# A change to a kernel

A Trainium2 kernel in Tile for eight cores. Each change is traced through the code before it is run; then its result is given, and at the end why.

## The inputs

From the reference program:

~~~python
D_MODEL = 1024
BATCH = 1
SEQ = 1024
DEPTH = 1
POOL_WIDTH = D_MODEL // 2
POOL_WINDOWS = (2, 4, 8, 16)
N_POOL_GROUPS = len(POOL_WINDOWS)
POOL_GROUP = POOL_WIDTH // N_POOL_GROUPS
SSD_HEAD_DIM = 64
SSD_INNER = D_MODEL
SSD_HEADS = SSD_INNER // SSD_HEAD_DIM
SSD_GROUPS = 2
SSD_HPG = SSD_HEADS // SSD_GROUPS
SSD_STATE = 128
CONV_WIDTH = 4
CHUNK = 128
CONV_CH = SSD_INNER + 2 * SSD_GROUPS * SSD_STATE
MIX_WIDTH = POOL_WIDTH + SSD_INNER
OFF_POOL = 0
OFF_Z = OFF_POOL + POOL_WIDTH
OFF_XBC = OFF_Z + SSD_INNER
OFF_DT = OFF_XBC + CONV_CH
IN_WIDTH = OFF_DT + SSD_HEADS
D_FF = 4 * D_MODEL
N_MOD = 6
EPS = 1e-5
kernel_name = "hybrid_pool_ssd_adaln_block"
_drawn_inputs = setup_float32
def setup_float32(seed: int = 0) -> dict:
    key = jax.random.key(0)
    ks = jax.random.split(key, 20)
    f32 = jnp.float32
    L = DEPTH
    x = jax.random.normal(ks[0], (BATCH, SEQ, D_MODEL), f32)
    c = jax.random.normal(ks[1], (BATCH, D_MODEL), f32)
    w_ada = jax.random.normal(ks[2], (L, D_MODEL, N_MOD * D_MODEL), f32) * D_MODEL ** -0.5
    b_ada = jax.random.normal(ks[3], (L, N_MOD * D_MODEL), f32) * 0.02
    g_mix = 1.0 + 0.02 * jax.random.normal(ks[4], (L, D_MODEL), f32)
    w_in = jax.random.normal(ks[5], (L, D_MODEL, IN_WIDTH), f32) * D_MODEL ** -0.5
    conv_w = jax.random.normal(ks[6], (L, CONV_WIDTH, CONV_CH), f32) * CONV_WIDTH ** -0.5
    conv_b = jax.random.normal(ks[7], (L, CONV_CH), f32) * 0.02
    dt0 = jnp.exp(jax.random.uniform(ks[8], (L, SSD_HEADS), f32, np.log(1e-3), np.log(1e-1)))
    dt_bias = dt0 + jnp.log(-jnp.expm1(-dt0))
    a_log = jnp.log(jax.random.uniform(ks[9], (L, SSD_HEADS), f32, 1.0, 16.0))
    d_skip = 1.0 + 0.1 * jax.random.normal(ks[10], (L, SSD_HEADS), f32)
    g_ssd = 1.0 + 0.02 * jax.random.normal(ks[11], (L, SSD_INNER), f32)
    w_pool = jax.random.normal(ks[12], (L, N_POOL_GROUPS, POOL_GROUP, POOL_GROUP), f32) * POOL_GROUP ** -0.5
    pool_scale = 1.0 + 0.1 * jax.random.normal(ks[13], (L, POOL_WIDTH), f32)
    w_out = jax.random.normal(ks[14], (L, MIX_WIDTH, D_MODEL), f32) * MIX_WIDTH ** -0.5
    g_mlp = 1.0 + 0.02 * jax.random.normal(ks[15], (L, D_MODEL), f32)
    w_up = jax.random.normal(ks[16], (L, D_MODEL, D_FF), f32) * D_MODEL ** -0.5
    w_down = jax.random.normal(ks[17], (L, D_FF, D_MODEL), f32) * D_FF ** -0.5
    g_final = 1.0 + 0.02 * jax.random.normal(ks[18], (D_MODEL,), f32)
    return {"x": x, "c": c, "w_ada": w_ada, "b_ada": b_ada, "g_mix": g_mix, "w_in": w_in,
            "conv_w": conv_w, "conv_b": conv_b, "dt_bias": dt_bias, "a_log": a_log,
            "d_skip": d_skip, "g_ssd": g_ssd, "w_pool": w_pool, "pool_scale": pool_scale,
            "w_out": w_out, "g_mlp": g_mlp, "w_up": w_up, "w_down": w_down, "g_final": g_final}
def setup_float32(seed=0):
    import zlib
    import numpy as np
    out = dict(_drawn_inputs(seed))
    spreads = {}
    factors = {'g_mix': 4.339,
     'conv_b': 6.597,
     'd_skip': 200.0,
     'g_ssd': 18.032,
     'g_mlp': 11.399,
     'g_final': 23.919,
     'pool_scale': 2.974}
    for name, (base, spread) in spreads.items():
        noise = np.random.default_rng([zlib.crc32(name.encode()), seed]).standard_normal(out[name].shape)
        drawn = base * np.exp(spread * noise) if base else spread * noise
        out[name] = __import__('jax').numpy.asarray(drawn.astype(out[name].dtype))
    for name, factor in factors.items():
        out[name] = (out[name] * factor).astype(out[name].dtype)
    return out
def setup_inputs():
    return {k: jnp.asarray(v).astype(jnp.bfloat16) for k, v in setup_float32(0).items()}
~~~

## The kernel

This version passes the check below. Parts that the changes do not touch are left out, as marked.

~~~python
import numpy as np
import ml_dtypes
import concourse.bass as bass
import concourse.tile as tile
from concourse import mybir
from concourse.libnrt import (
    PhysicalAddress,
    get_dma_mask_from_physical,
    logical_to_physical_core_id,
)
F32 = mybir.dt.float32
BF = mybir.dt.bfloat16
ALU = mybir.AluOpType
ACTF = mybir.ActivationFunctionType
EPS = 1e-5
GROUPS = [list(range(8))]
OFF_Z, OFF_XBC, OFF_DT = 512, 1536, 3072
HAL = 16
SYNC = mybir.DependencyInfo(mybir.DependencyClass.Sync, mybir.DependencyReason.DATA)
NEG = -1.0e30
def input_shard_spec():
    return {
        "w_ada": (None, ("core_a", "core_b", "hbm"), None),
        "c": (None, ("core_a", "core_b", "hbm")),
        "w_up": (None, None, ("core_b", "hbm")),
        "w_down": (None, ("core_b", "hbm"), None),
    }
def _tables():
    tab = np.zeros((8, 128, 80), np.float32)
    for c in range(8):
        tab[c, :, 0] = 0.0 if c == 0 else 1.0
        for g, w in enumerate((2, 4, 8, 16)):
            for l in range(16):
                tab[c, :, 1 + g * 16 + l] = w / min(l + 1, w) if c == 0 else 1.0
        for j in range(8):
            for i in range(8):
                tab[c, i, 65 + j] = 1.0 if j < i < c else 0.0
            tab[c, 8, 65 + j] = 0.0 if j < c else NEG
    return tab
def _phys(arm, rank):
    node = arm.logical - arm.logical % 8
    return logical_to_physical_core_id(node + rank, arm.node_id_4, trn_type="TRN2")
def kernel(tc, ins, outs):
    nc = tc.nc
    V, S, T, G, P = nc.vector, nc.scalar, nc.tensor, nc.gpsimd, nc.sync
    ident_d = nc.inline_tensor(np.eye(128).astype(ml_dtypes.bfloat16), name="c_ident")
    ident32_d = nc.inline_tensor(np.eye(128, dtype=np.float32), name="c_ident32")
    tri = np.triu(np.ones((128, 128), np.float32))
    triu_d = nc.inline_tensor(tri, name="c_triu")
    masktab = np.where(tri > 0, 0.0, NEG).astype(ml_dtypes.bfloat16)
    mask_d = nc.inline_tensor(masktab, name="c_mask")
    selp = np.zeros((96, 16), np.float32)
    for k in range(96):
        if k % 32 < 16:
            selp[k, k % 32] = 1.0
    sel_d = nc.inline_tensor(selp.astype(ml_dtypes.bfloat16), name="c_selp")
    tab_d = nc.inline_tensor(_tables(), name="c_tab")
    from contextlib import ExitStack
    with ExitStack() as es:
        pool = es.enter_context(tc.sbuf_pool(name="sb", bufs=1))
        psp = es.enter_context(tc.psum_pool(name="ps", bufs=8))
        def sb(shape, dt, name, tag=None):
            return pool.tile(shape, dt, name=name, tag=tag or name)
        def ps(shape, dt, name):
            return psp.tile(shape, dt, name=name, tag="ps")
        modr1 = sb([128, 8, 16], F32, "modr1")
# ... lines 67 to 72 left out
        ROWS = ((0, 72), (72, 128))
        prt_in = [
            [sb([128, 8, b - a], BF, f"prt_in{w}{i}") for i in range(3)] for w, (a, b) in enumerate(ROWS)
        ]
        fin = [nc.dram_tensor(f"fin{w}", [8, b - a, 1024], BF) for w, (a, b) in enumerate(ROWS)]
# ... lines 78 to 91 left out
        def hold(load, dep):
            tc.add_manual_dep(load.ins, dep.ins.name, SYNC, reason="keep the DMA engines free")
# ... lines 94 to 102 left out
        P.dma_start(out=c_sb[:], in_=ins["c"].rearrange("o p -> p o"))
# ... lines 104 to 107 left out
        P.dma_start(out=x_sb[:], in_=ins["x"][0][bass.ds(pid * 128, 128), :])
        xh_sb = sb([16, 1024], BF, "xh_sb")
        hoff = ((pid + 7) % 8) * 128 + 112
        P.dma_start(out=xh_sb[:], in_=ins["x"][0][bass.ds(hoff, 16), :])
        ident = sb([128, 128], BF, "ident")
        S.dma_start(out=ident[:], in_=ident_d[:])
        ba = sb([48, 128], BF, "ba")
        S.dma_start(out=ba[:], in_=ins["b_ada"][0].rearrange("(a b) -> a b", a=48))
        wi_b = sb([128, 8, 256], BF, "wi_b")
        P.dma_start(out=wi_b[:, 0:3, :], in_=w_in[:, 0:3, OFF_XBC + 1024 : OFF_XBC + 1280])
        tab = sb([128, 80], F32, "tab")
        P.dma_start(out=tab[:], in_=tab_d[bass.ds(pid, 1), :, :].rearrange("o p c -> (o p) c"))
        wi_d = sb([128, 8, 16], BF, "wi_d")
        P.dma_start(out=wi_d[:], in_=w_in[:, :, OFF_DT:3088])
        wi_x = sb([128, 8, 1024], BF, "wi_x")
        ones = sb([128, 128], BF, "ones")
# ... lines 124 to 130 left out
        vecs = sb([5, 1536], BF, "vecs")
        gmix = sb([1, 1024], BF, "gmix", tag="upw")
        dvec = sb([128, 3, 16], BF, "dvec")
        G.dma_start(out=vecs[1:5, :], in_=ins["conv_w"][0])
        G.dma_start(out=vecs[0:1, :], in_=ins["conv_b"][0:1, :])
        G.dma_start(out=gmix[:], in_=ins["g_mix"][0:1, :])
        G.dma_start(out=dvec[:, 0, :], in_=ins["dt_bias"][0:1, :].partition_broadcast(128))
        G.dma_start(out=dvec[:, 1, :], in_=ins["a_log"][0:1, :].partition_broadcast(128))
        vec3 = sb([3, 1536], BF, "vec3", tag="MT")
        V.memset(vec3[:, 1024:1536], 0.0)
        pwm = ps([128, 4, 128], F32, "pwm")
        def keep_busy(n):
            for _ in range(n):
                T.matmul(pwm[:], lhsT=wrm[:, 0:128], rhs=wrm[:, 0:128].unsqueeze(1).to_broadcast([128, 4, 128]), start=True, stop=True)
        keep_busy(7)
        eps = sb([128, 1], F32, "eps")
        V.memset(eps[:], EPS)
        cz = sb([128, 1], BF, "cz")
        cd = sb([128, 1], F32, "cd")
        V.tensor_scalar_add(cd[:], ce[:], 1.0)
        cr = sb([128, 1], F32, "cr")
        V.reciprocal(cr[:], cd[:])
        V.tensor_mul(cz[:], c_sb[:], cr[:])
        pm1 = ps([128, 16], F32, "pm1")
        for j in range(16):
            pm1_last = T.matmul(
                pm1[:, j : j + 1], lhsT=wa1[:, j * 128 : j * 128 + 128], rhs=cz[:], start=True, stop=True
            )
            if j == 7:
                keep_busy(1)
        keep_busy(4)
        ms1 = sb([128, 16], F32, "ms1", tag="ms2")
        V.tensor_copy(ms1[:], pm1[:])
        sq = sb([128, 1024], BF, "sq")
        ssx = sb([128, 1], F32, "ssx")
        ssx2 = sb([128, 1], F32, "ssx2")
        S.activation(sq[:, 0:640], x_sb[:, 0:640], ACTF.Square, accum_out=ssx[:])
        V.tensor_tensor_reduce(
            sq[:, 640:1024], x_sb[:, 640:1024], x_sb[:, 640:1024], 1.0 / 1024, EPS, ALU.mult, ALU.add, ssx2[:]
        )
        inc = cc.remote_dma_broadcast_einops(
            modr1[:], ms1[:], remote_sem=s_m1, repeat="R p c -> S p R c"
        )
        cc.wait_inc(s_m1, inc, acquire=[modr1[:]])
        wi_c = sb([128, 8, 256], BF, "wi_c")
        wi_p = sb([128, 8, 512], BF, "wi_p")
# ... lines 177 to 179 left out
        for i in range(4):
# ... lines 181 to 184 left out
            if i == 0:
                triu = sb([128, 128], F32, "triu")
                P.dma_start(out=triu[:], in_=triu_d[:])
                selp_sb = sb([96, 16], BF, "selp_sb")
                P.dma_start(out=selp_sb[:], in_=sel_d[:])
        P.dma_start(out=wi_c[:], in_=w_in[:, :, OFF_XBC + 1280 : OFF_XBC + 1536])
        P.dma_start(out=wi_z[:, :, 0:512], in_=w_in[:, :, OFF_Z : OFF_Z + 512])
        P.dma_start(out=dvec[:, 2, :], in_=ins["d_skip"][0:1, :].partition_broadcast(128))
        ident32 = sb([128, 128], F32, "ident32")
        P.dma_start(out=ident32[:], in_=ident32_d[:])
        P.dma_start(out=wi_p[:], in_=w_in[:, :, 0:512])
        wa2 = sb([128, 4096], BF, "wa2")
        P.dma_start(out=wa2[:, 0:2048], in_=w_ada[:, 2048:4096])
        P.dma_start(out=vec3[1:2, 0:1024], in_=ins["g_mlp"][0:1, :])
        P.dma_start(out=vec3[2:3, 0:1024], in_=ins["g_final"][:].unsqueeze(0))
        P.dma_start(out=vec3[0:1, 0:512], in_=ins["pool_scale"][0:1, :])
        P.dma_start(out=vec3[0:1, 512:1536], in_=ins["g_ssd"][0:1, :])
        maskneg = sb([128, 128], BF, "maskneg")
        P.dma_start(out=maskneg[:], in_=mask_d[:])
        def rstd(out, ss, n):
            S.activation(out, ss, ACTF.Ln, scale=1.0 / n, bias=eps[0 : out.shape[0], :])
            S.activation(out, out, ACTF.Exp, scale=-0.5)
        rx = sb([128, 1], F32, "rx")
        S.activation(rx[:], ssx[:], ACTF.Ln, scale=1.0 / 1024, bias=ssx2[:])
        S.activation(rx[:], rx[:], ACTF.Exp, scale=-0.5)
        pxH = ps([128, 8, 16], BF, "pxH")
        for t in range(8):
            T.transpose(pxH[:, t, :], xh_sb[:, t * 128 : t * 128 + 128], ident[0:16, 0:16])
        xhT = sb([128, 8, 16], BF, "xhT")
        V.tensor_copy(xhT[:], pxH[:])
        sqh = sb([128, 8, 16], BF, "sqh")
        V.tensor_mul(sqh[:], xhT[:], xhT[:])
        pv = ps([128, 12, 8], BF, "pv")
        for j in range(12):
            T.transpose(pv[:, j, 0:5], vecs[:, j * 128 : j * 128 + 128], ident[0:5, 0:5])
        for j in range(8):
            T.transpose(pv[:, j, 6:7], gmix[:, j * 128 : j * 128 + 128], ident[0:1, 0:1])
        pba = ps([128, 48], BF, "pba")
        T.transpose(pba[:], ba[:], ident[0:48, 0:48])
        keep_busy(1)
        phs = ps([128, 16], F32, "phs")
        for t in range(8):
            T.matmul(phs[:], lhsT=ones[:], rhs=sqh[:, t, :], start=t == 0, stop=t == 7)
        hw = sb([128, 12, 4], F32, "hw")
        S.mul(hw[:], pv[:, :, 1:5], 0.5)
        xn = sb([128, 1024], BF, "xn")
        V.tensor_scalar(xn[:], x_sb[:], rx[:], None, ALU.mult)
        vg = sb([128, 8], F32, "vg")
        V.tensor_copy(vg[:], pv[:, 0:8, 6])
        baT = sb([128, 48], F32, "baT")
        V.tensor_copy(baT[:], pba[:])
        rh = sb([128, 16], F32, "rh")
        rstd(rh[:], phs[:], 1024)
        pxT = [ps([128, 4, 128], BF, "pxT") for _ in range(2)]
        for t in range(8):
            T.transpose(pxT[t % 2][:, t // 2, :], xn[:, t * 128 : t * 128 + 128], ident[:])
        keep_busy(4)
        diag = sb([128, 12, 4, 128], BF, "diag", tag="diag")
        def mk_diag(j, eng):
            if eng == "g":
                G.tensor_tensor(
                    diag[:, j, :, :], ident[:].unsqueeze(1).to_broadcast([128, 4, 128]),
                    hw[:, j, :].unsqueeze(2).to_broadcast([128, 4, 128]), ALU.mult,
                )
                return
            for k in range(4):
                V.tensor_scalar(diag[:, j, k, :], ident[:], hw[:, j, k : k + 1], None, ALU.mult)
        for j in (8, 9, 0, 1, 2, 3, 4, 5, 6, 7):
            mk_diag(j, "g")
        sel = sb([96, 16, 128], BF, "sel")
        G.tensor_copy(sel[:], selp_sb[:].unsqueeze(2).to_broadcast([96, 16, 128]))
        xT = sb([128, 8, 128], BF, "xT")
        m1 = sb([128, 16], F32, "m1")
        V.tensor_reduce(m1[:], modr1[:].rearrange("p r c -> p c r"), mybir.AxisListType.X, ALU.add)
        V.tensor_add(m1[:], m1[:], baT[:, 0:16])
        sh1 = m1[:, 0:8]
        g1 = sb([128, 8], F32, "g1")
        V.scalar_tensor_tensor(g1[:], m1[:, 8:16], 1.0, vg[:], ALU.add, ALU.mult)
        V.tensor_scalar(rh[:], rh[:], tab[:, 0:1], None, ALU.mult)
        xnhT = sb([128, 8, 16], F32, "xnhT", tag="rr")
        V.tensor_tensor(xnhT[:], xhT[:], rh[:].unsqueeze(1).to_broadcast([128, 8, 16]), ALU.mult)
        uT = sb([128, 8, 144], BF, "uT")
        shm = sb([128, 8], F32, "shm")
        uh = sb([128, 8, 16], F32, "uh")
        def u_tile(t):
            if t % 2 == 0:
                V.tensor_scalar(
                    uT[:, t, 16:144], pxT[0][:, t // 2, :], g1[:, t : t + 1], sh1[:, t : t + 1],
                    ALU.mult, ALU.add,
                )
            else:
                S.activation(
                    uT[:, t, 16:144], pxT[1][:, t // 2, :], ACTF.Identity,
                    bias=sh1[:, t : t + 1], scale=g1[:, t : t + 1],
                )
        V.tensor_scalar(shm[:], sh1[:], tab[:, 0:1], None, ALU.mult)
        V.tensor_tensor(uh[:], xnhT[:], g1[:].unsqueeze(2).to_broadcast([128, 8, 16]), ALU.mult)
        V.tensor_tensor(
            uT[:, :, 0:16], uh[:], shm[:].unsqueeze(2).to_broadcast([128, 8, 16]), ALU.add
        )
        for t in range(8):
            u_tile(t)
        pdt = ps([128, 16], F32, "pdt")
        pb = [ps([128, 132], F32, "pb") for _ in range(2)]
        for t in range(8):
            T.matmul(pdt[:], lhsT=uT[:, t, 16:144], rhs=wi_d[:, t, :], start=t == 0, stop=t == 7)
            for q in range(2):
                T.matmul(
                    pb[q][:], lhsT=wi_b[:, t, q * 128 : q * 128 + 128], rhs=uT[:, t, 12:144],
                    start=t == 0, stop=t == 7,
                )
        ub = sb([128, 12, 132], BF, "ub")
        def chan_proj(w, c0, n, dst, d0, h0, engs):
            for i in range(0, n, 2):
                p = ps([128, 2, 144 - h0], F32, "pcp")
                for q in range(2):
                    for t in range(8):
                        T.matmul(
                            p[:, q, :],
                            lhsT=w[:, t, c0 + (i + q) * 128 : c0 + (i + q) * 128 + 128],
                            rhs=uT[:, t, h0:144],
                            start=t == 0,
                            stop=t == 7,
                        )
                if engs[i // 2] == "v":
                    V.tensor_copy(dst[:, d0 + i : d0 + i + 2, :], p[:])
                else:
                    S.copy(dst[:, d0 + i : d0 + i + 2, :], p[:])
        V.tensor_copy(ub[:, 8, :], pb[0][:])
        S.copy(ub[:, 9, :], pb[1][:])
        dv = sb([128, 3, 16], F32, "dv")
        V.tensor_copy(dv[:, 0:2, :], dvec[:, 0:2, :])
        av = sb([128, 16], F32, "av")
        S.activation(av[:], dv[:, 1, :], ACTF.Exp)
        dtx = sb([128, 16], F32, "dtx")
        V.tensor_add(dtx[:], pdt[:], dv[:, 0, :])
        dab = sb([128, 16], F32, "dab")
        V.scalar_tensor_tensor(dab[:], dtx[:], -1.0, dtx[:], ALU.mult, ALU.max)
# ... lines 323 to 336 left out
        for t in range(8):
            T.transpose(pxr[:, t, :], x_sb[:, t * 128 : t * 128 + 128], ident[:])
        S.copy(xT[:], pxr[:])
        pac = ps([128, 48], F32, "pac")
        T.matmul(pac[:, 0:16], lhsT=triu[:], rhs=da[:], start=True, stop=True)
        T.matmul(pac[:, 16:32], lhsT=ones32[:], rhs=da[:], start=True, stop=True)
        acum = sb([128, 32], F32, "acum")
# ... lines 344 to 357 left out
        def silu_from(p_ap, dst_ap, shape, name, scale=1.0):
            th = pool.tile(shape, F32, name="th_" + name, tag="th", bufs=4)
            S.activation(th[:], p_ap, ACTF.Tanh, scale=scale)
            V.scalar_tensor_tensor(dst_ap, th[:], 1.0, p_ap, ALU.add, ALU.mult)
        def conv_rows(j0, n, p):
            T.matmul(
                p[:], lhsT=ones[0:1, :], rhs=cbh[:, j0 * 128 : (j0 + n) * 128], start=True, stop=False,
                skip_group_check=True,
            )
            for j in range(n):
                for k in range(4):
                    T.matmul(
                        p[:, j * 128 : j * 128 + 128], lhsT=ub[:, j0 + j, 1 + k : 129 + k],
                        rhs=diag[:, j0 + j, k, :], start=False, stop=k == 3, skip_group_check=True,
                    )
# ... lines 373 to 391 left out
        def hb(t16, g):
            return t16[:, g * 8 : g * 8 + 8].unsqueeze(2).to_broadcast([128, 8, 64])
        def h3(t, g):
            return t[:, g * 512 : g * 512 + 512].rearrange("p (r c) -> p r c", c=64)
# ... lines 396 to 418 left out
        def z_proj(g, k0, k1):
            for t in range(k0, k1):
                T.matmul(
                    pz[g][:], lhsT=uT[:, t, 16:144], rhs=wi_z[:, t, g * 512 : g * 512 + 512],
                    start=t == 0, stop=t == 7,
                )
# ... lines 425 to 445 left out
        P.dma_start(out=wpool[:], in_=ins["w_pool"][0].rearrange("g c d -> c g d"))
        P.dma_start(out=wa2[:, 2048:3072], in_=w_ada[:, 4096:5120])
# ... lines 448 to 460 left out
        def z_out(g):
            silu_from(pz[g][:], zs[:, g * 512 : g * 512 + 512], [128, 512], "z", scale=0.5)
# ... lines 463 to 503 left out
        up = sb([128, 4, 144], F32, "up", tag="sf")
        upw = sb([128, 4, 128], F32, "upw", tag="upw")
        for i in (0, 2):
            p = ps([128, 2, 144], F32, "pcp")
            for q in range(2):
                for t in range(8):
                    T.matmul(
                        p[:, q, :], lhsT=wi_p[:, t, (i + q) * 128 : (i + q) * 128 + 128], rhs=uT[:, t, :],
                        start=t == 0, stop=t == 7,
                    )
            S.copy(up[:, i : i + 2, :], p[:])
            for q in range(2):
                S.activation(
                    upw[:, i + q, :], p[:, q, 16:144], ACTF.Copy, scale=float((2, 4, 8, 16)[i + q])
                )
        pact = ps([16, 128], F32, "pact")
        T.matmul(pact[:], lhsT=da[:], rhs=triu[:], start=True, stop=True)
        V.tensor_copy(A3[0:16, :], pact[:])
        r3 = sb([96, 128], F32, "r3")
        V.tensor_tensor(r3[32:48, :], pact[:], A3[0:16, :], ALU.subtract)
        V.tensor_copy(A3[32:48, :], r3[32:48, :])
        V.tensor_tensor(r3[64:80, :], r3[32:48, :], A3[32:48, :], ALU.subtract)
        V.tensor_copy(A3[64:80, :], r3[64:80, :])
        nA3 = sb([96, 128], BF, "nA3")
        V.tensor_scalar_mul(nA3[:], A3[:], -1.0)
        pv3 = ps([128, 12, 4], BF, "pv3")
        for j in range(12):
            T.transpose(pv3[:, j, 0:3], vec3[:, j * 128 : j * 128 + 128], ident[0:3, 0:3])
        vT3 = sb([128, 12, 3], F32, "vT3")
        V.tensor_copy(vT3[:], pv3[:, :, 0:3])
        psw = sb([128, 4], F32, "psw")
        for g in range(4):
            V.tensor_scalar(psw[:, g : g + 1], vT3[:, g, 0:1], 1.0 / (2, 4, 8, 16)[g], None, ALU.mult)
        pv_ = nc.vector.partition_id()
        peer_rank = [
# ... lines 539 to 543 left out
        ymT = sb([128, 12, 128], BF, "ymT", tag="ymT")
        s2 = sb([128, 4, 144], F32, "s2", tag="cbh")
        s4 = sb([128, 4, 144], F32, "s4", tag="ub")
        pT = sb([128, 4, 128], BF, "pT")
        G.tensor_add(s2[:, :, 1:144], up[:, :, 1:144], up[:, :, 0:143])
        G.tensor_add(s4[:, 1:4, 3:144], s2[:, 1:4, 3:144], s2[:, 1:4, 1:142])
        G.tensor_add(s2[:, 2:4, 7:144], s4[:, 2:4, 7:144], s4[:, 2:4, 3:140])
        z_out(1)
        S.preload_act_table_set("natural_log_exp_and_others")
        pyo = [ps([128, 512], F32, "pyo") for _ in range(2)]
        for g in range(2):
            T.matmul(
                pyo[g][:], lhsT=bcT[:, 2 + g, :],
                rhs=st_pr[:, 4 * g : 4 * g + 4, :].rearrange("p a b -> p (a b)"), start=True, stop=True,
            )
            V.tensor_tensor(h3(yoe, g), pyo[g][:].rearrange("p (r c) -> p r c", c=64), hb(ea, g), ALU.mult)
        pm2 = ps([128, 32], F32, "pm2")
        for j in range(32):
            T.matmul(
                pm2[:, j : j + 1], lhsT=wa2[:, j * 128 : j * 128 + 128], rhs=cz[:], start=True, stop=True
            )
        ms2 = sb([128, 32], F32, "ms2")
        ms2_ins = V.tensor_copy(ms2[:], pm2[:])
        inc2 = cc.remote_dma_broadcast_einops(
            modr2[:], ms2[:], remote_sem=s_m2, repeat="R p c -> S p R c"
        )
        cc.wait_inc(s_m2, inc2, acquire=[modr2[:]])
        for i in range(2):
            ld = P.dma_start(out=wu[:, :, 512 * i : 512 * i + 512], in_=w_up[:, :, 512 * i : 512 * i + 512])
            if i == 0:
                hold(ld, ms2_ins)
        P.dma_start(out=wd[:, 0:2, :], in_=w_down[:, 0:2, :])
        G.tensor_add(s4[:, 3, 15:144], s2[:, 3, 15:144], s2[:, 3, 7:136])
        for g, src in enumerate((s2, s4, s2, s4)):
            G.tensor_mul(src[:, g, 16:32], src[:, g, 16:32], tab[:, 1 + 16 * g : 17 + 16 * g])
            G.tensor_tensor(pT[:, g, :], src[:, g, 16:144], upw[:, g, :], ALU.subtract)
        dcy = sb([128, 16, 128], BF, "dcy", tag="dcy")
        MT = sb([128, 16, 128], BF, "MT", tag="MT")
        sc = sb([128, 2, 128], BF, "sc")
        def seg(q):
            pseg = ps([128, 4, 128], F32, "pseg")
            T.matmul(
                pseg[:], lhsT=ident[:], rhs=maskneg[:].unsqueeze(1).to_broadcast([128, 4, 128]),
                start=True, stop=False, skip_group_check=True,
            )
            T.matmul(
                pseg[:], lhsT=nA3[:], rhs=sel[:, 4 * q : 4 * q + 4, :], start=False, stop=False,
                skip_group_check=True,
            )
            for r in range(4):
                T.matmul(
                    pseg[:, r, :], lhsT=sel[:, 4 * q + r, :], rhs=A3[:], start=False, stop=r == 3,
                    skip_group_check=True,
                )
            S.activation(dcy[:, 4 * q : 4 * q + 4, :], pseg[:], ACTF.Exp)
        def mt(q):
            V.tensor_tensor(
                MT[:, 4 * q : 4 * q + 4, :], dcy[:, 4 * q : 4 * q + 4, :],
                sc[:, q // 2, :].unsqueeze(1).to_broadcast([128, 4, 128]), ALU.mult,
            )
        psc = ps([128, 2, 128], F32, "psc")
        seg(0)
        for g in range(2):
            T.matmul(psc[:, g, :], lhsT=bcT[:, g, :], rhs=bcT[:, 2 + g, :], start=True, stop=True)
        S.copy(sc[:], psc[:])
        mt(0)
        seg(1)
        mt(1)
        seg(2)
        mt(2)
        seg(3)
        mt(3)
        pyd = [None, None]
        def ydiag(g):
            sl = slice(g * 512, g * 512 + 512)
            p = pyd[g] = ps([128, 512], F32, "pyd")
            for i, src in enumerate((xsd, yoe)):
                T.matmul(
                    p[:], lhsT=ident[:], rhs=src[:, sl], start=i == 0, stop=False, skip_group_check=True
                )
            for r in range(8):
                T.matmul(
                    p[:, r * 64 : r * 64 + 64], lhsT=MT[:, g * 8 + r, :],
                    rhs=xdt[:, (g * 8 + r) * 64 : (g * 8 + r) * 64 + 64], start=False, stop=True,
                    skip_group_check=True,
                )
        yn = sb([128, 1024], BF, "yn", tag="xn")
# ... lines 631 to 633 left out
        def y_sum(g):
            sl = slice(g * 512, g * 512 + 512)
            V.scalar_tensor_tensor(yt[:, sl], pyd[g][:], 0.5, zs[:, sl], ALU.mult, ALU.mult)
            S.activation(sq[:, sl], yt[:, sl], ACTF.Square, accum_out=ssy[:, g : g + 1])
            rstd(ry[:, g : g + 1], ssy[:, g : g + 1], 512)
        def y_out(g):
            sl = slice(g * 512, g * 512 + 512)
            pyT = ps([128, 4, 128], BF, "pyT")
            for j in range(4):
                T.transpose(pyT[:, j, :], yn[:, g * 512 + j * 128 : g * 512 + j * 128 + 128], ident[:])
            V.tensor_tensor(
                ymT[:, 4 + 4 * g : 8 + 4 * g, :], pyT[:],
                vT3[:, 4 + 4 * g : 8 + 4 * g, 0].unsqueeze(2).to_broadcast([128, 4, 128]), ALU.mult,
            )
        ydiag(0)
        ppl = ps([128, 4, 128], F32, "ppl")
        for g in range(4):
            T.matmul(ppl[:, g, :], lhsT=wpool[:, g, :], rhs=pT[:, g, :], start=True, stop=True)
        ydiag(1)
        y_sum(0)
        V.tensor_tensor(ymT[:, 0:4, :], ppl[:], psw[:].unsqueeze(2).to_broadcast([128, 4, 128]), ALU.mult)
        y_sum(1)
        po = [ps([128, 2, 128], F32, "po") for _ in range(4)]
        for q in range(4):
            T.matmul(
                po[q][:], lhsT=wrm[0:1, 0:128], rhs=wrm[0:1, 0:128].unsqueeze(1).to_broadcast([1, 2, 128]), start=True, stop=False,
                skip_group_check=True,
            )
        def out_proj(q, k0, k1):
            for i in range(2):
                j = 2 * q + i
                for k in range(k0, k1):
                    T.matmul(
                        po[q][:, i, :], lhsT=wo[j // 4][:, k, (j % 4) * 128 : (j % 4) * 128 + 128],
                        rhs=ymT[:, k, :], start=False, stop=k == 11, skip_group_check=True,
                    )
        out_proj(0, 0, 4)
        out_proj(1, 0, 4)
        V.tensor_scalar(yn[:, 0:512], yt[:, 0:512], ry[:, 0:1], None, ALU.mult)
        gfd = sb([128, 8, 128], BF, "gfd", tag="xdt")
        for j in range(8):
            G.tensor_scalar(gfd[:, j, :], ident[:], vT3[:, j, 2:3], None, ALU.mult)
        y_out(0)
        for q in (2, 3):
            out_proj(q, 0, 4)
        V.tensor_scalar(yn[:, 512:1024], yt[:, 512:1024], ry[:, 1:2], None, ALU.mult)
        y_out(1)
        u2 = sb([128, 8, 132], BF, "u2")
# ... lines 682 to 693 left out
        h1 = sb([128, 8, 128], F32, "h1", tag="wa1")
# ... lines 695 to 712 left out
        for i in range(2):
            S.copy(gfb[:, 512 * i : 512 * i + 512], pgf[i][:].rearrange("p a b -> p (a b)"))
        def send(src, cases, local):
            for arm in tc.SwitchCoreId([mybir.EngineType.Pool], n=256):
                me = arm.logical % 8
                for r, dst, sem in cases(me):
# ... lines 719 to 723 left out
                    cc.remote_dma_fused(
                        [
                            bass.RemoteDMATransfer(
                                dma_engine_mask=mask, srcs=[src], dsts=[dst],
                                alu_op=bass.HOSTGEN_ALU_COPY,
                            )
                        ],
                        local_sem=local,
                    )
                cc.wait_inc(local, 16 * len(cases(me)), acquire_for_writing=[src])
        send(u2[:], lambda me: [(me ^ i, u2par[i - 1][:], s_u2[i - 1]) for i in (1, 2, 3)], s_u2l)
        for i in range(3):
            cc.wait_inc(s_u2[i], 16, acquire=[u2par[i][:]])
        fo = sb([128, 8, 128], BF, "fo", tag="xs")
        fp = sb([128, 3, 8, 128], BF, "fp", tag="wo0")
        rr = sb([128, 128], F32, "rr")
        pu = [ps([128, 3, 132], F32, "pu") for _ in range(3)]
        T.matmul(
            pu[0][:], lhsT=wrm[0:1, 0:128], rhs=wrm[0:1, :].unsqueeze(1).to_broadcast([1, 3, 132]), start=True, stop=False,
            skip_group_check=True,
        )
        for k in range(8):
            for m in range(3):
                T.matmul(
                    pu[0][:, m, 0:129], lhsT=wu[:, k, m * 128 : m * 128 + 128], rhs=u2[:, k, 0:129],
                    start=False, stop=k == 7, skip_group_check=True,
                )
        for m in range(3, 8):
# ... lines 752 to 756 left out
            if m == 3:
                pss = ps([128, 128], F32, "pss")
                for j in range(8):
                    T.matmul(pss[:], lhsT=ones[:], rhs=sqb[:, j, :], start=j == 0, stop=j == 7)
                rstd(rr[:], pss[:], 1024)
        inc_rr = cc.remote_dma_broadcast_einops(
            rr_all[:], rr[:], remote_sem=s_rr, repeat="R p c -> S p R c", local_sem=s_rrl
        )
        cc.wait_inc(s_rr, inc_rr, acquire=[rr_all[:]])
# ... lines 766 to 771 left out
        def relu2(p, m0, n, r, dst):
            th = pool.tile([128, 4, 128], F32, name="rl", tag="th", bufs=4)
            t = th[:, 0:n, :]
            V.tensor_tensor(t, p, r.to_broadcast([128, n, 128]), ALU.mult)
            for m in range(n):
                S.activation(t[:, m, :], t[:, m, :], ACTF.Relu, bias=bu[:, m0 + m : m0 + m + 1])
            G.tensor_mul(dst[:, m0 : m0 + n, :], t, t)
        for i in range(3):
            n = min(3, 8 - 3 * i)
            S.copy(bu[:, 3 * i : 3 * i + n], pu[i][:, 0:n, 128])
        for i in range(3):
            n = min(3, 8 - 3 * i)
            relu2(pu[i][:, 0:n, 0:128], 3 * i, n, rr[:].unsqueeze(1), fo)
        for i in range(3):
            for h in range(2):
                p = ps([128, 4, 128], F32, "pup")
                for m in range(4):
                    c0 = (4 * h + m) * 128
                    for k in range(8):
                        T.matmul(
                            p[:, m, :], lhsT=wu[:, k, c0 : c0 + 128], rhs=u2par[i][:, k, 0:128],
                            start=k == 0, stop=k == 7,
                        )
                relu2(p[:], 4 * h, 4, rr_peer[i], fp[:, i, :, :])
                for k in {0: (0, 1), 1: (2, 3), 2: (4, 5), 3: (6, 7)}.get(2 * i + h, ()):
                    V.tensor_mul(wd[:, k, :], wd[:, k, :], gfb[:])
        b0 = ROWS[1][0]
        hl = sb([128, 2, 8, 128 - b0], BF, "hl", tag="dcy")
        S.copy(hl[:, 0, :, :], h1[:, :, b0:128])
        V.tensor_tensor(hl[:, 1, :, :], h1[:, :, b0:128], hl[:, 0, :, :], ALU.subtract)
        cc.wait_inc(
            s_rrl, G.remote_dma_broadcast_local_sem_inc, acquire_for_writing=[rr[:]], block_collective=True
        )
        prt = sb([128, 3, 1024], BF, "prt", tag="wo1")
        h2 = [sb([128, 8, 72], BF, "h2a", tag="xdec"), sb([128, 8, 64], BF, "h2b", tag="xsd")]
        sqf = [sb([128, 8, 72], BF, "sqfa", tag="sqb"), sb([128, 8, 64], BF, "sqfb", tag="xn")]
        G.memset(h2[1][:, :, 56:64], 0.0)
        G.memset(sqf[1][:, :, 56:64], 0.0)
        o = [sb([72, 1024], BF, "oa", tag="h_a"), sb([128, 512], BF, "ob", tag="sq")]
        rf = sb([128, 2], F32, "rf")
        out_r = outs[0][0].rearrange("(r n) c -> r n c", n=128)
        def peer(w, i):
            a, b = ROWS[w]
            n = b - a
            dst = prt[:, i, 8 * a : 8 * b].rearrange("p (j r) -> p j r", r=n)
            for q in range(2):
                p = ps([128, 4, n], F32, "pd")
                for j in range(4):
                    for k in range(8):
                        T.matmul(
                            p[:, j, :], lhsT=wd[:, k, (4 * q + j) * 128 : (4 * q + j) * 128 + 128],
                            rhs=fp[:, i, k, a:b], start=k == 0, stop=k == 7,
                        )
                if q == 1:
                    V.tensor_copy(dst[:, 4:8, :], p[:])
                else:
                    S.copy(dst[:, 0:4, :], p[:])
            send(dst, lambda me: [(me ^ (i + 1), prt_in[w][i][:], s_pt[w][i])], s_ptl[w][i])
            cc.wait_inc(s_pt[w][i], 16, acquire=[prt_in[w][i][:]])
        def own(w):
            a, b = ROWS[w]
            pdo = []
            for q in range(2):
                p = ps([128, 4, b - a], F32, "pdo")
                pdo.append(p)
                if w == 1:
                    T.matmul(
                        p[:], lhsT=ident[:], rhs=prt_in[w][0][:, 4 * q : 4 * q + 4, :], start=True, stop=False,
                        skip_group_check=True,
                    )
                    for i in range(2):
                        T.matmul(
                            p[:], lhsT=ident[:], rhs=hl[:, i, 4 * q : 4 * q + 4, :], start=False, stop=False,
                            skip_group_check=True,
                        )
                for i in range(4):
                    j = 4 * q + i
                    for k in range(8):
                        T.matmul(
                            p[:, i, :], lhsT=wd[:, k, j * 128 : j * 128 + 128], rhs=fo[:, k, a:b],
                            start=False if w else k == 0, stop=not w and k == 7, skip_group_check=w == 1,
                        )
            return pdo
        def add(w, i):
            a, b = ROWS[w]
            V.tensor_add(h1[:, :, a:b], h1[:, :, a:b], prt_in[w][i][:])
        def close(w, pdo):
            a, b = ROWS[w]
            n = b - a
            h_, s_ = h2[w], sqf[w]
            if w == 1:
                for i in (1, 2):
                    for q in range(2):
                        T.matmul(
                            pdo[q][:], lhsT=ident[:], rhs=prt_in[w][i][:, 4 * q : 4 * q + 4, :], start=False,
                            stop=i == 2, skip_group_check=True,
                        )
                V.tensor_copy(h_[:, 0:4, 0:n], pdo[0][:])
                V.tensor_mul(s_[:, 0:4, 0:n], h_[:, 0:4, 0:n], h_[:, 0:4, 0:n])
                S.copy(h_[:, 4:8, 0:n], pdo[1][:])
                S.activation(s_[:, 4:8, 0:n], pdo[1][:], ACTF.Square)
                return
            for q in range(2):
                hq = h1[:, 4 * q : 4 * q + 4, a:b]
                V.tensor_add(hq, pdo[q][:], hq)
            for q in range(2):
# ... lines 878 to 883 left out
        def finish(w):
# ... lines 885 to 917 left out
            V.tensor_scalar(
                o[w][:, c : 2 * c], pO[1][:].rearrange("p a b -> p (a b)"), r_, None, ALU.mult
            )
        def collect(w):
            r0, r1 = ROWS[w]
            engines = [mybir.EngineType.Pool, mybir.EngineType.SP]
            queues = [P, P]
# ... lines 925 to 930 left out
            def srcs(me):
                return [
                    (
                        o[1][64 * h : 64 * h + 56, :] if w else o[0][:, 512 * h : 512 * h + 512],
                        fin[w][me][:, 512 * h : 512 * h + 512],
                    )
                    for h in range(2)
                ]
            for arm in tc.SwitchCoreId(engines, n=256):
                me = arm.logical % 8
                if me == 0:
                    for h, (src, _) in enumerate(srcs(0)):
                        own_queue.dma_start(out=out_r[0, r0:r1, 512 * h : 512 * h + 512], in_=src)
                    for g, (a, b) in enumerate(groups):
                        n = 0
                        for r in range(a, b):
# ... lines 947 to 955 left out
                else:
                    pd = _phys(arm, 0)
                    pa = PhysicalAddress.from_phys(pd)
                    mask = get_dma_mask_from_physical(arm.pa.phys, pd)
                    (g,) = [g for g, (a, b) in enumerate(groups) if a <= me < b]
                    bits = [i for i in range(16) if mask >> i & 1]
                    parts = srcs(me)
                    masks = [sum(1 << i for i in bits[h :: len(parts)]) for h in range(len(parts))]
                    cc.remote_dma_fused(
                        [
                            bass.RemoteDMATransfer(
                                dma_engine_mask=mask, srcs=[src],
                                dsts=[
                                    bass.Dst(dst, rid=arm.pa.rid, pnc=pa.pnc, write_sem=s_fin[w][g].sem)
                                ],
                                alu_op=bass.HOSTGEN_ALU_COPY,
                            )
                            for mask, (src, dst) in zip(masks, parts)
                        ],
                        local_sem=s_finl[w],
                    )
                    cc.wait_inc(s_finl[w], len(bits), acquire_for_writing=[o[w][:]])
        for i in range(3):
            peer(0, i)
        add(0, 0)
        add(0, 1)
        pdo = own(0)
        close(0, pdo)
        peer(1, 0)
        finish(0)
        collect(0)
        peer(1, 1)
        peer(1, 2)
        pdo = own(1)
        close(1, pdo)
        finish(1)
        collect(1)
~~~

## The check

Each version is built for the chip and then run in the instruction-level simulator with its race detector on. The run must end, and the outputs must be finite and agree with the reference within bounds. A version can fail by a data race, a semaphore race, a deadlock, NaN or inf, wrong values, a read of memory that it has not written, or a refusal by the build. The simulator fills memory that was never written with NaN and refuses most reads of bytes that still belong to an earlier tile. Tile gives a tile its slot at its first write; tiles of one tag take their slots in the order in which the code first writes them, while other ready work may be reordered; a deadlock over slots is found when the kernel is built. The race detector takes semaphore waits and drains, with what follows from them, as order. Queue order serves between TensorE's matmuls and transposes, except in the row-tile case below; on another engine it does not order a compute instruction's write after an earlier compute instruction's read, whatever the distance. It also counts as data races, when nothing orders them, two engines on one PSUM bank and 32-partition quadrant, reads included; two matmuls from different row tiles of one tiling mode into one bank and quadrant; and two Pool instructions in which different Q7 cores both read or both write the same 16 partitions, the cores being counted from each operand's start partition. A wait on an engine's compute instruction covers its earlier compute instructions. Most reads of SBUF or PSUM bytes last written under another tensor's name are refused, padding included.

## Change 1, to the kernel above

~~~diff
--- before.py
+++ after.py
@@ -47,8 +47,6 @@
     ident32_d = nc.inline_tensor(np.eye(128, dtype=np.float32), name="c_ident32")
     tri = np.triu(np.ones((128, 128), np.float32))
     triu_d = nc.inline_tensor(tri, name="c_triu")
-    masktab = np.where(tri > 0, 0.0, NEG).astype(ml_dtypes.bfloat16)
-    mask_d = nc.inline_tensor(masktab, name="c_mask")
     selp = np.zeros((96, 16), np.float32)
     for k in range(96):
         if k % 32 < 16:
@@ -158,7 +156,7 @@
             )
             if j == 7:
                 keep_busy(1)
-        keep_busy(4)
+        keep_busy(3)
         ms1 = sb([128, 16], F32, "ms1", tag="ms2")
         V.tensor_copy(ms1[:], pm1[:])
         sq = sb([128, 1024], BF, "sq")
@@ -199,8 +197,6 @@
         P.dma_start(out=vec3[2:3, 0:1024], in_=ins["g_final"][:].unsqueeze(0))
         P.dma_start(out=vec3[0:1, 0:512], in_=ins["pool_scale"][0:1, :])
         P.dma_start(out=vec3[0:1, 512:1536], in_=ins["g_ssd"][0:1, :])
-        maskneg = sb([128, 128], BF, "maskneg")
-        P.dma_start(out=maskneg[:], in_=mask_d[:])
         def rstd(out, ss, n):
             S.activation(out, ss, ACTF.Ln, scale=1.0 / n, bias=eps[0 : out.shape[0], :])
             S.activation(out, out, ACTF.Exp, scale=-0.5)
@@ -221,10 +217,10 @@
             T.transpose(pv[:, j, 6:7], gmix[:, j * 128 : j * 128 + 128], ident[0:1, 0:1])
         pba = ps([128, 48], BF, "pba")
         T.transpose(pba[:], ba[:], ident[0:48, 0:48])
-        keep_busy(1)
         phs = ps([128, 16], F32, "phs")
         for t in range(8):
             T.matmul(phs[:], lhsT=ones[:], rhs=sqh[:, t, :], start=t == 0, stop=t == 7)
+        keep_busy(1)
         hw = sb([128, 12, 4], F32, "hw")
         S.mul(hw[:], pv[:, :, 1:5], 0.5)
         xn = sb([128, 1024], BF, "xn")
@@ -235,6 +231,9 @@
         V.tensor_copy(baT[:], pba[:])
         rh = sb([128, 16], F32, "rh")
         rstd(rh[:], phs[:], 1024)
+        V.tensor_scalar(rh[:], rh[:], tab[:, 0:1], None, ALU.mult)
+        xnhT = sb([128, 8, 16], F32, "xnhT", tag="rr")
+        V.tensor_tensor(xnhT[:], xhT[:], rh[:].unsqueeze(1).to_broadcast([128, 8, 16]), ALU.mult)
         pxT = [ps([128, 4, 128], BF, "pxT") for _ in range(2)]
         for t in range(8):
             T.transpose(pxT[t % 2][:, t // 2, :], xn[:, t * 128 : t * 128 + 128], ident[:])
@@ -260,9 +259,6 @@
         sh1 = m1[:, 0:8]
         g1 = sb([128, 8], F32, "g1")
         V.scalar_tensor_tensor(g1[:], m1[:, 8:16], 1.0, vg[:], ALU.add, ALU.mult)
-        V.tensor_scalar(rh[:], rh[:], tab[:, 0:1], None, ALU.mult)
-        xnhT = sb([128, 8, 16], F32, "xnhT", tag="rr")
-        V.tensor_tensor(xnhT[:], xhT[:], rh[:].unsqueeze(1).to_broadcast([128, 8, 16]), ALU.mult)
         uT = sb([128, 8, 144], BF, "uT")
         shm = sb([128, 8], F32, "shm")
         uh = sb([128, 8, 16], F32, "uh")
@@ -286,12 +282,12 @@
             u_tile(t)
         pdt = ps([128, 16], F32, "pdt")
         pb = [ps([128, 132], F32, "pb") for _ in range(2)]
-        for t in range(8):
-            T.matmul(pdt[:], lhsT=uT[:, t, 16:144], rhs=wi_d[:, t, :], start=t == 0, stop=t == 7)
+        for i, t in enumerate((1, 3, 0, 5, 2, 7, 4, 6)):
+            T.matmul(pdt[:], lhsT=uT[:, t, 16:144], rhs=wi_d[:, t, :], start=i == 0, stop=i == 7)
             for q in range(2):
                 T.matmul(
                     pb[q][:], lhsT=wi_b[:, t, q * 128 : q * 128 + 128], rhs=uT[:, t, 12:144],
-                    start=t == 0, stop=t == 7,
+                    start=i == 0, stop=i == 7,
                 )
         ub = sb([128, 12, 132], BF, "ub")
         def chan_proj(w, c0, n, dst, d0, h0, engs):
@@ -564,6 +560,10 @@
             )
         ms2 = sb([128, 32], F32, "ms2")
         ms2_ins = V.tensor_copy(ms2[:], pm2[:])
+        G.tensor_add(s4[:, 3, 15:144], s2[:, 3, 15:144], s2[:, 3, 7:136])
+        for g, src in enumerate((s2, s4, s2, s4)):
+            G.tensor_mul(src[:, g, 16:32], src[:, g, 16:32], tab[:, 1 + 16 * g : 17 + 16 * g])
+            G.tensor_tensor(pT[:, g, :], src[:, g, 16:144], upw[:, g, :], ALU.subtract)
         inc2 = cc.remote_dma_broadcast_einops(
             modr2[:], ms2[:], remote_sem=s_m2, repeat="R p c -> S p R c"
         )
@@ -573,21 +573,13 @@
             if i == 0:
                 hold(ld, ms2_ins)
         P.dma_start(out=wd[:, 0:2, :], in_=w_down[:, 0:2, :])
-        G.tensor_add(s4[:, 3, 15:144], s2[:, 3, 15:144], s2[:, 3, 7:136])
-        for g, src in enumerate((s2, s4, s2, s4)):
-            G.tensor_mul(src[:, g, 16:32], src[:, g, 16:32], tab[:, 1 + 16 * g : 17 + 16 * g])
-            G.tensor_tensor(pT[:, g, :], src[:, g, 16:144], upw[:, g, :], ALU.subtract)
         dcy = sb([128, 16, 128], BF, "dcy", tag="dcy")
         MT = sb([128, 16, 128], BF, "MT", tag="MT")
         sc = sb([128, 2, 128], BF, "sc")
         def seg(q):
             pseg = ps([128, 4, 128], F32, "pseg")
             T.matmul(
-                pseg[:], lhsT=ident[:], rhs=maskneg[:].unsqueeze(1).to_broadcast([128, 4, 128]),
-                start=True, stop=False, skip_group_check=True,
-            )
-            T.matmul(
-                pseg[:], lhsT=nA3[:], rhs=sel[:, 4 * q : 4 * q + 4, :], start=False, stop=False,
+                pseg[:], lhsT=nA3[:], rhs=sel[:, 4 * q : 4 * q + 4, :], start=True, stop=False,
                 skip_group_check=True,
             )
             for r in range(4):
@@ -597,15 +589,15 @@
                 )
             S.activation(dcy[:, 4 * q : 4 * q + 4, :], pseg[:], ACTF.Exp)
         def mt(q):
-            V.tensor_tensor(
-                MT[:, 4 * q : 4 * q + 4, :], dcy[:, 4 * q : 4 * q + 4, :],
-                sc[:, q // 2, :].unsqueeze(1).to_broadcast([128, 4, 128]), ALU.mult,
+            V.scalar_tensor_tensor(
+                MT[:, 4 * q : 4 * q + 4, :], dcy[:, 4 * q : 4 * q + 4, :], 1.0,
+                sc[:, q // 2, :].unsqueeze(1).to_broadcast([128, 4, 128]), ALU.min, ALU.mult,
             )
         psc = ps([128, 2, 128], F32, "psc")
         seg(0)
         for g in range(2):
             T.matmul(psc[:, g, :], lhsT=bcT[:, g, :], rhs=bcT[:, 2 + g, :], start=True, stop=True)
-        S.copy(sc[:], psc[:])
+        V.tensor_tensor(sc[:], psc[:], triu[:].unsqueeze(1).to_broadcast([128, 2, 128]), ALU.mult)
         mt(0)
         seg(1)
         mt(1)
@@ -795,10 +787,6 @@
                 relu2(p[:], 4 * h, 4, rr_peer[i], fp[:, i, :, :])
                 for k in {0: (0, 1), 1: (2, 3), 2: (4, 5), 3: (6, 7)}.get(2 * i + h, ()):
                     V.tensor_mul(wd[:, k, :], wd[:, k, :], gfb[:])
-        b0 = ROWS[1][0]
-        hl = sb([128, 2, 8, 128 - b0], BF, "hl", tag="dcy")
-        S.copy(hl[:, 0, :, :], h1[:, :, b0:128])
-        V.tensor_tensor(hl[:, 1, :, :], h1[:, :, b0:128], hl[:, 0, :, :], ALU.subtract)
         cc.wait_inc(
             s_rrl, G.remote_dma_broadcast_local_sem_inc, acquire_for_writing=[rr[:]], block_collective=True
         )
@@ -975,8 +963,13 @@
                         local_sem=s_finl[w],
                     )
                     cc.wait_inc(s_finl[w], len(bits), acquire_for_writing=[o[w][:]])
-        for i in range(3):
-            peer(0, i)
+        peer(0, 0)
+        b0 = ROWS[1][0]
+        hl = sb([128, 2, 8, 128 - b0], BF, "hl", tag="dcy")
+        S.copy(hl[:, 0, :, :], h1[:, :, b0:128])
+        V.tensor_tensor(hl[:, 1, :, :], h1[:, :, b0:128], hl[:, 0, :, :], ALU.subtract)
+        peer(0, 1)
+        peer(0, 2)
         add(0, 0)
         add(0, 1)
         pdo = own(0)
~~~

### Trace

1. The hunks, in order.
 - `masktab`, `mask_d`: removed.
 - `keep_busy(4)` after `pm1` becomes 3, on the `pwm` bank.
 - `maskneg` and its load on P: removed, with tag `maskneg`.
 - `keep_busy(1)` moves from before `phs` to after its matmuls.
 - The scaling of `rh` and the write of `xnhT` (tag `rr`) move up, ahead of `pxT`.
 - `pdt` and `pb` accumulate over t in the order 1, 3, 0, 5, 2, 7, 4, 6.
 - The last `s4`, `s2`, `pT` work on G moves ahead of the `modr2` broadcast.
 - `seg` drops the mask matmul, and the `nA3` matmul takes `start=True`.
 - `mt` takes a minimum with 1.0, and `sc` is now written by V as `psc` times `triu`.
 - `hl` (tag `dcy`) moves from before the `s_rrl` wait to after `peer(0, 0)`.

2. Removed mask names. The printed readers of `maskneg` and `mask_d` are the load and `seg`, and both go. The load wrote no shared tile and carried no manual dependency. SBUF shrinks by 256 bytes a partition. `tri` stays for `triu_d`.

3. PSUM slots around `keep_busy`. `pwm` takes its slot at `keep_busy(7)` and keeps it until the last `keep_busy(4)` after `pxT`, which is unchanged. Moving one call past `phs` leaves the order of first writes in tag `ps` as pwm, pm1, pxH, pv, pba, phs, pxT, pxT. That is eight tiles for eight slots, and no new tile enters. The fillers write only `pwm`, so `phs` keeps its own bank and its accumulation.

4. Is `xnhT` early for its inputs? `rstd(rh[:], phs[:], 1024)` comes just before. `tab` is loaded on P, and `xhT` was copied from `pxH`. None depends on `m1`. The later reader `uh` still follows. In tag `rr` the code still writes `xnhT` first and the tile `rr` much later, after the readers of `xnhT`. Tile orders V's reads after ACT's write by semaphore.

5. Reordered projection. For i=0, t=1: `start=True` for `pdt`, `pb[0]` and `pb[1]`. For i=3, t=5: both flags are false. For i=7, t=6: `stop=True`. The tuple holds each of 0 to 7 once. The three tiles hold three different banks, so no `start` clears another group's bits; the PSUM page of the Trainium skill makes that clear bank-wide. Only the fp32 sum order changes.

6. Moved G work. `s4[:, 3, 15:144]` reads `s2[:, 3, 7:136]`, written by the third printed G add over groups 2:4. `upw` comes from ACT and `tab` from the early load. All G operands start at partition 0, so Q7 core k owns the same 16 partitions in each. Could the wait for `modr2` form a cycle? The moved work needs neither `modr2` nor `ms2`; it needs `tab`, from the early load, and `up` and `upw`, whose matmuls are earlier. Moving it ahead of the broadcast only delays the send by finite work.

7. `seg` by hand. For q=0 the first matmul has lhsT `nA3[:]` of 96 × 128 and rhs of 96 × 4 × 128. It writes 128 partitions × 512 fp32, exactly the 2048-byte bank, with `start=True`. Every element is therefore overwritten and its bit set. The four matmuls r=0..3 add to columns 128r to 128r+127. At q=3 the heads are 12..15, the same pattern. All five matmuls use K=96 from partition 0, so they share one row position. `nA3` is whole `A3` times −1.0, and `A3` was already read whole here, so no new bytes are read.

8. Is the causal side right? `pseg[p, r, f]` is A[f] − A[p]. The old mask was zero where `tri[p, f]` is 1, that is p ≤ f. `psc[p, g, f]` has B on partitions and C on the free axis, so multiplying by `triu` keeps the same p ≤ f. On that side A decreases with f, so the exponential is at most about 1 and the minimum changes only rounding on the diagonal. On the other side `sc` is exactly 0.

9. What does Exp produce where f < p? The decay's sign lies in lines left out, but a decay makes A[f] − A[p] positive there. With `a_log` up to log 16 and `g_mix` scaled by 4.339, dt can average some tenths, so 127 steps can exceed 88 and Exp gives +inf in `dcy`. The ScalarE page of the Trainium skill gives +Inf only for +Inf inputs and does not give the overflow value. A bare product with 0 would be NaN. The new line takes `ALU.min` with 1.0 first: min(inf, 1) = 1, then 1 × 0 = 0. `MT` is thus finite and zero there, and `ydiag` sees the same values. The stated condition is that outputs be finite, and that is met; a monitor that objects to a transient inf in `dcy` would fail this line, so it remains the main risk.

10. Operand rules. `sc` has one PSUM input (`psc`) and one SBUF input (`triu`), with shapes 128 × 2 × 128; the PSUM page of the Trainium skill allows VectorE one PSUM input. In `mt`, all tensors are in SBUF from partition 0, and the argument order matches the `g1` line. `triu` has its own tag and was filled by P before `pac`, so it survives. V now writes `sc` and reads it in `mt(0)`, an order Tile tracks.

11. `hl` after `peer(0, 0)`. `hl` is first written after `mt(3)`, the last reader of `dcy` printed, and no other printed tile has that tag. It reads `h1[:, :, 72:128]`. The printed writers of `h1` after that point, `add(0, ·)` and `close(0, ·)`, cover columns 0:72. Its first use is `own(1)`, much later, and `own` looks the name up when called. The part of `send` left out decides nothing about `hl`, whose two instructions are on ACT and V and need nothing from the transfer.

12. Weighing. No order, slot or shape fault is found. The riskiest new access is the possibly infinite `dcy` read by `mt`. It is closed for the outputs by `ALU.min` with 1.0 before the multiplication by the masked `sc`. The forecast is a pass, with an objection to inf on the way as the likeliest failure.

Verdict before the run: it passes the check (chance of passing: 69 in 100).

### Result

The version produced NaN or inf.

~~~text
concourse.bass_interp.WorkerFailure: Worker process crashed during simulation: 1 (exit code 1), 2 (exit code 1), 3 (exit code 1), 6 (exit code 1), 7 (exit code 1)
Worker 1 raised bass_rust.NonfiniteError: dt.float32@pseg_828_set:[[512, 128], [1, 512]]_acted has 16384 nonfinite elements, 25%
(The other workers' errors are in this exception's `raised`, and on stderr.)
~~~

## Trying a fix

Step 9 found it. Worker 1's message names `pseg`, acted upon by Exp; its 16384 nonfinite elements, 25% of 128 × 512, fit within the 4 × 8128 elements where f < p. The bound must come before Exp; `mt` is too late.

~~~diff
--- before.py
+++ after.py
@@ -588,4 +588,5 @@
                     skip_group_check=True,
                 )
+            V.tensor_scalar(pseg[:], pseg[:], 0.0, None, ALU.min)
             S.activation(dcy[:, 4 * q : 4 * q + 4, :], pseg[:], ACTF.Exp)
         def mt(q):
~~~

Exp now sees nothing above 0, so `dcy` is at most about 1; where p ≤ f only rounding at the diagonal changes, and elsewhere `sc` is 0. The clamp is an fp32 write in place in PSUM, between the matmuls and ACT, an order Tile tracks. No tile or slot is added. The remaining risk is a second fault in the moved G work, `xnhT` or `hl`, hidden by the early stop; it looks small. Chance of passing: 87 in 100.

The patched version passed the check.

The pass confirms that bounding `pseg` before Exp is enough here, and that the early stop hid no second failure of this check; the patched version was not run on a chip. The clamp removes the inf before Exp can make it; where f < p `sc` is 0 either way, so by the printed arithmetic the outputs change by at most rounding at the diagonal. It gives up the direct step from the matmuls to ACT: Exp now waits for a V instruction on the same bank. `ALU.min` with 1.0 in `mt` is left with at most rounding to trim. The moved hunks passed together, none tested alone.

## Why change 1 failed

The deciding rule is in the check's list of failures, which names "NaN or inf" without limiting it to the outputs; the run raised it on an activation's result. Before the change the `ident` matmul of `maskneg` protected these lines: where f < p it put about −1e30 under the sum, and Exp gave 0.

In `mt` an inf in `dcy` would become min(inf, 1) × 0 = 0. On a chip that value is harmless by the printed arithmetic, and only the checker objects (not run).

The trace in hindsight. Step 9 went wrong at its close. It worked out that Exp can give +inf in `dcy`, then wrote "The stated condition is that outputs be finite, and that is met". The check also lists "NaN or inf" as a failure by itself, without limiting it to the outputs. That reading was not tested against those words.

Step 9 also left the size at "can exceed 88". With dt of some tenths, a rate near 16 and up to 127 steps, the sum is several hundred, so overflow was to be expected in the steep heads. That estimate rests on lines left out, which form dt and `da`; the run's message is what shows the overflow.

Step 12 repeats the error. It calls the inf the riskiest access and takes `ALU.min` as closing it, although that instruction reads `dcy` only after Exp has written it. The patched version takes the minimum on `pseg`, one instruction earlier.

The eight slots in step 3, the t order in step 5 and the operands in step 10 recount correctly.

To carry over. When a mask before an Exp is replaced by a clamp and a zero product after it, bound the Exp's unmasked argument with the given inputs: this check stops at an inf in the activation's result, even one that a later instruction would discard.
